# A change to a kernel

A Trainium2 kernel in raw Bass. Each change is traced through the code before it is run; then its result is given, and at the end why.

## The inputs

From the reference program:

~~~python
D_MODEL = 2048
BATCH = 1
SEQ = 256
DEPTH = 2
F32 = jnp.float32
ALPHA = (2.0 * DEPTH) ** 0.25
BETA = (8.0 * DEPTH) ** -0.25
RWKV_HEAD_DIM = 64
RWKV_DIM = D_MODEL // 2
RWKV_HEADS = RWKV_DIM // RWKV_HEAD_DIM
DECAY_LORA = 96
ICL_LORA = 96
GATE_LORA = 256
W_DECAY_SCALE = 0.606531
RWKV_GN_EPS = 64e-5
RWKV_SHIFT_COLS = 3 * RWKV_DIM + DECAY_LORA + ICL_LORA + GATE_LORA
GLA_HEADS = 4
GLA_VDIM = D_MODEL // 2
GLA_KDIM = GLA_VDIM // 2
GLA_DK = GLA_KDIM // GLA_HEADS
GLA_DV = GLA_VDIM // GLA_HEADS
GLA_GATE_LORA = 16
GLA_GATE_NORMALIZER = 16.0
GLA_CHUNK = 64
AB_IN = RWKV_SHIFT_COLS + 2 * GLA_KDIM + GLA_VDIM + GLA_GATE_LORA + GLA_VDIM
AB_OUT = RWKV_DIM + GLA_VDIM
DIFF_HEAD_DIM = 64
DIFF_V_DIM = 2 * DIFF_HEAD_DIM
DIFF_HEADS = D_MODEL // DIFF_V_DIM
DIFF_Q_DIM = DIFF_HEADS * 2 * DIFF_HEAD_DIM
DIFF_VDIM_TOT = DIFF_HEADS * DIFF_V_DIM
Q_BLOCK = 128
ROPE_THETA = 10000.0
D_FF = -(-(8 * D_MODEL) // (3 * 256)) * 256
N_EVEN = (DEPTH + 1) // 2
~~~

The reference program's inputs, by name, type and shape:

~~~text
x: float32 [1, 256, 2048]
c: float32 [1, 2048]
ada_w: float32 [2, 2, 2048, 6144]
ada_b: float32 [2, 2, 6144]
ln_g: float32 [2, 2, 2048]
ln_b: float32 [2, 2, 2048]
ffn_w_in: float32 [2, 2048, 11264]
ffn_w_out: float32 [2, 5632, 2048]
ab_w_in: float32 [1, 2048, 6608]
ab_w_out: float32 [1, 2048, 2048]
rwkv_mu: float32 [1, 3520]
rwkv_w0: float32 [1, 2, 1024]
rwkv_w_up: float32 [1, 2, 96, 1024]
rwkv_a0: float32 [1, 1024]
rwkv_a_up: float32 [1, 96, 1024]
rwkv_g_up: float32 [1, 256, 1024]
rwkv_k_k: float32 [1, 1024]
rwkv_k_a: float32 [1, 1024]
rwkv_r_k: float32 [1, 16, 64]
rwkv_gn_g: float32 [1, 1024]
rwkv_gn_b: float32 [1, 1024]
gla_gate_up: float32 [1, 2, 16, 512]
gla_gate_b: float32 [1, 2, 512]
gla_norm_g: float32 [1, 256]
diff_w_in: float32 [1, 2048, 6144]
diff_w_out: float32 [1, 2048, 2048]
diff_lambda: float32 [1, 4, 64]
diff_subln_g: float32 [1, 128]
~~~

## The kernel

This version passes the check below. Parts that the changes do not touch are left out, as marked.

~~~python
from contextlib import ExitStack
import numpy as np
import concourse.bass as bass
from concourse import mybir
ALU = mybir.AluOpType
ACT = mybir.ActivationFunctionType
F32 = mybir.dt.float32
F32R = mybir.dt.float32r
AX_X = mybir.AxisListType.X
P = 128
D = 2048
SEQ = 256
# ... lines 13 to 20 left out
PAIRS = RW // P
# ... lines 22 to 35 left out
Z = Z_OG + GH * DV
ABC = -(-Z // W)
# ... lines 38 to 44 stand in the diff
LAMBDA_INIT = 0.8 - 0.6 * float(np.exp(-0.3))
EPS = 1e-5
# ... lines 47 to 49 left out
T_GB, T_NG, T_SUB, T_C = 220, 228, 230, 231
T_ADA = 247
# ... lines 52 to 58 stand in the diff
def constants():
    c = np.zeros((P, C_N), np.float32)
    p = np.arange(P)
    c[:, C_ID:C_ID + P] = np.eye(P)
    c[:, C_ONES:C_ONES + P] = 1.0
    c[:, C_HEADS:C_HEADS + P] = (p[:, None] // HN == p[None, :] // HN)
    s, t = (p % CH)[:, None], np.arange(CH)[None, :]
    c[:, C_SCORE:C_SCORE + P] = np.concatenate([s < t, s <= t], 1)
    c[:, C_SCORE + P:C_SCORE + 2 * P] = np.concatenate([s > t, s >= t], 1)
    same = p[:, None] // CH == p[None, :] // CH
    c[:, C_GLA:C_GLA + P] = same & (p[:, None] <= p[None, :])
    c[:, C_GLA + P:C_GLA + 2 * P] = same & (p[:, None] >= p[None, :])
    for d in range(2):
        for lv in range(LEVELS):
            b = 1 << lv
            row, col = (p % CH)[:, None], np.arange(CH)[None, :]
# ... lines 75 to 82 stand in the diff
        ang = ((i * P + p).astype(np.float32)[:, None] * inv[None, :]).astype(np.float32)
        c[:, C_COS + 32 * i:C_COS + 32 * i + 32] = np.cos(ang)
        c[:, C_SIN + 32 * i:C_SIN + 32 * i + 32] = np.sin(ang)
    c[:, C_I2:C_I2 + CH] = np.eye(CH)[np.arange(P) % CH]
    c[:, C_FOLD:C_FOLD + P] = p[:, None] % 32 == p[None, :] % 32
    return c
def build_trunk(nc, x_in, c_in, ada_w, ada_b, ln_g, ln_b, ffn_w_in, ffn_w_out, ab_w_in, ab_w_out,
                rwkv_mu, rwkv_w0, rwkv_w_up, rwkv_a0, rwkv_a_up, rwkv_g_up, rwkv_k_k, rwkv_k_a,
                rwkv_r_k, rwkv_gn_g, rwkv_gn_b, gla_gate_up, gla_gate_b, gla_norm_g,
                diff_w_in, diff_w_out, diff_lambda, diff_subln_g, consts, out):
    with ExitStack() as ctx:
        def sb(name, shape, dt=F32, stack=ctx):
            return stack.enter_context(nc.sbuf_tensor("s_" + name, shape, dt))
        def sem(name):
            return ctx.enter_context(nc.semaphore(name))
        cst = sb("cst", [P, C_N])
# ... lines 99 to 129 left out
        r2 = ExitStack()
# ... lines 131 to 136 left out
        r2 = ExitStack()
        rows = sb("rows", [P, 4, P], stack=r2)
        r2.close()
        r2 = ExitStack()
# ... lines 141 to 149 left out
        R_e1 = sb("R_e1", [P, 2 * NCH * (CH + 2) + 4], stack=r2)
# ... lines 151 to 154 left out
        R_rkr = sb("R_rkr", [P, SEQ], stack=r2)
        R_GB = sb("R_GB", [P, 2, NU, P], stack=r2)
# ... lines 157 to 166 stand in the diff
        R_y = sb("R_y", [P, NCH, CH], stack=r2)
        R_yn = sb("R_yn", [P, NCH, CH], stack=r2)
        R_st = sb("R_st", [P, NCH, 6], stack=r2)
        R_mv = sb("R_mv", [P, NCH, 2], stack=r2)
        R_bonus = sb("R_bonus", [P, 3, SEQ], stack=r2)
        R_g = sb("R_g", [P, 4, SEQ], stack=r2)
        R_dec = sb("R_dec", [P, 3, NCH, 2], stack=r2)
        r2.close()
        r2 = ExitStack()
# ... lines 176 to 202 left out
        R_KR = rawf[:, 0:3 * NU * P].rearrange("p (b u n) -> p b u n", b=3, n=P)
        R_GA = rawf[:, 3 * NU * P:6 * NU * P].rearrange("p (b u n) -> p b u n", b=3, n=P)
        R_up = rawf[:, 6 * NU * P:6 * NU * P + 5 * P].rearrange("p (a n) -> p a n", n=P)
        R_lora = rawf[:, 6 * NU * P + 5 * P:6 * NU * P + 5 * P + 4 * SEQ].rearrange("p (j t) -> p j t", t=SEQ)
        R_AB = [xf[:, 8 + 4 * b:12 + 4 * b].rearrange("p k (u s n) -> p (k u) s n", s=2, n=CH) for b in range(2)]
        R_pad = R_GB[:].rearrange("p b u n -> p (b u n)")[:, 0:4 * (SEQ + 2)].rearrange("p (j t) -> p j t", t=SEQ + 2)
        e1_at = R_e1[:, 1:1 + 2 * NCH * (CH + 2)].rearrange("p (d c j) -> p d c j", d=2, j=CH + 2)[:, :, :, 0:CH]
        e1_before = R_e1[:].rearrange("p (d q) -> p d q", d=2)[:, :, 0:NCH * (CH + 2)].rearrange(
# ... lines 211 to 213 left out
        py = ctx.enter_context(nc.psum_tensor("py", [P, 2, W], F32))
        pt = ctx.enter_context(nc.psum_tensor("pt", [P, 2, W], F32))
# ... lines 216 to 234 stand in the diff
            return tile[:].rearrange("p u n -> p (u n)")
        ada_flat = ada[:].rearrange("p a b -> p (a b)")
# ... lines 237 to 249 left out
        def head_cols(j, h):
            at = BLOCKS.index((j, h // 4)) * W + h % 4 * P
            return slice(at, at + P)
        def pair_cols(j, m):
            at = BLOCKS.index((j, m // 2)) * W + m % 2 * 2 * P
            return slice(at, at + 2 * P)
# ... lines 256 to 261 left out
                       + [(q, 4, i) for i, q in enumerate((13, 14, 24, 26, 27, 37, 39, 40))]
                       + [(q, 5, i) for i, q in enumerate(range(43, 51))])
# ... lines 264 to 270 stand in the diff
        const_in = sem("const_in")
        rows_zero = sem("rows_zero")
# ... lines 273 to 328 left out
        q_done = sem("q_done")
        qc_ready = sem("qc_ready")
        first_ready = sem("first_ready")
        bonus_out = sem("bonus_out")
        vc_ready = sem("vc_ready")
# ... lines 334 to 340 stand in the diff
        ys_rstd = sem("ys_rstd")
        ybd_ready = sem("ybd_ready")
# ... lines 343 to 413 left out
        u_done = sem("u_done")
        u_ready = sem("u_ready")
        s_done = sem("s_done")
        s_ready = sem("s_ready")
# ... lines 418 to 430 left out
        def early_load(sp, n):
# ... lines 432 to 435 left out
            if g < 4:
                to = adaw[:, n % 2].rearrange("p (k c n) -> p k c n", k=2, c=2)
                src = quarters[0, :, k, 0:2, g * W:(g + 1) * W]
                for kk in range(2):
                    sp.dma_start(to[:, kk], src[:, kk]).then_inc(wide_in[n % 2], 16)
            else:
                to = adaw[:, n % 2].rearrange("p (k n) -> p k n", k=2)
                cols = slice((g - 4) * D // 2, (g - 3) * D // 2)
                sp.dma_start(to, quarters[0, :, k, 2, cols]).then_inc(wide_in[n % 2], 16)
# ... lines 445 to 450 left out
        def high(act, c, s, width=W):
            act.wait_ge(raw_in[s], c * 16 + (16 * len(JOBS) + 16))
            act.wait_ge(unit_done, c * 4 + s + 1)
            act.activation(wh[:, s % 2, :, 0:width], raw[:, s, :, 0:width], ACT.Copy).then_inc(hi_done, 1)
# ... lines 455 to 496 left out
        def early_step(dve, n):
            q, g, i = EARLY[n]
            dve.wait_ge(wide_in[n % 2], sum(32 if EARLY[m][1] < 4 else 16 for m in range(n % 2, n + 1, 2)))
            for kk in range(2):
                frm, k = adaw[:, n % 2, kk * D // 2:(kk + 1) * D // 2], 2 * i + kk
                to = wide[:, 0:D // 2] if g < 4 else wide[:, D // 2:D]
                if k == 0:
                    dve.wait_ge(ada_cols, len(JOBS) + {1: 0, 2: 1, 3: 2, 4: 0, 5: 4}[g])
                    dve.tensor_scalar(to, frm, silu_c[:, 0:1], None, ALU.mult).then_inc(ada_step, 1)
                else:
                    dve.wait_ge(ada_step, JOB_STEPS + 2 * n + kk)
                    dve.scalar_tensor_tensor(to, frm, silu_c[:, k:k + 1], to, ALU.mult, ALU.add).then_inc(ada_step, 1)
        def early_cols(pe, g):
# ... lines 510 to 513 left out
            for j in range(8):
                mm = pe.matmul(pt[:, 1, j:j + 1], wide[:, at + j * P:at + (j + 1) * P], ones[:, 0:1], start=(j == 0), stop=True,
                               skip_group_check=True)
            mm.then_inc(ada_cols, 1)
        def quarter_store(dve, s):
            def quarter(tile):
                return tile.rearrange("p (a t) -> p a t", a=2)[:, :, QK * s:QK * s + QK]
            dve.wait_ge(ada_cols, len(JOBS) + s)
            dve.tensor_tensor(quarter(ada_flat[:, 0:2 * KT]), pt[:, 1, 0:8].rearrange("p (a t) -> p a t", a=2),
                              quarter(tab[:, T_ADA:T_ADA + 2 * KT]), ALU.add).then_inc(ada_out, 1)
# ... lines 524 to 528 left out
        def row_products(pe, b):
            k = b % KT
            pe.wait_ge(wide_in[b % 2], EARLY_IN[b % 2] + 16 * (b // 2) + 16)
            if b == KT:
                pe.wait_ge(rows_out, 1)
            for j in range(4):
                mm = pe.matmul(ROWS[32 * j:32 * j + 32], silu_c[:, k:k + 1].to_broadcast((P, 32)), adaw[:, b % 2, j * W:(j + 1) * W],
                               start=(k == 0), stop=(k == KT - 1), skip_group_check=True)
            mm.then_inc(rows_done, 1)
        def rows_copy(act, m):
            act.wait_ge(rows_done, KT * m + KT)
            act.activation(wide[:, 0:W], ROWS, ACT.Copy).then_inc(rows_copied, 1)
        def rows_turn(pe, m):
            pe.wait_ge(rows_copied, m + 1)
            for j in range(4):
                mm = pe.transpose(ROWS[:, j * P:(j + 1) * P], wide[:, j * P:(j + 1) * P], ident)
            mm.then_inc(rows_turned, 1)
        def rows_store(dve, m):
            dve.wait_ge(rows_turned, m + 1)
            at = 48 + KT * m
            dve.tensor_tensor(ada_flat[:, at:at + KT].rearrange("p (j b) -> p j b", j=4),
                              ROWS.rearrange("p (b j r) -> p j b r", j=4, r=32)[:, :, :, 0],
                              tab[:, T_ADA + at:T_ADA + at + KT].rearrange("p (j b) -> p j b", j=4), ALU.add).then_inc(rows_out, 1)
# ... lines 552 to 568 left out
        def fold_cols(pe, g, n, bank=None):
# ... lines 570 to 572 left out
            pe.matmul(bank[:, 0:64], cst[:, C_FOLD:C_FOLD + P], folded[:], start=True, stop=True).then_inc(ada_cols, 1)
        def fold_store(dve, g, bank=None):
# ... lines 575 to 590 left out
        def cond_store(dve, j, bank=None):
# ... lines 592 to 596 left out
        def multiply(pe, c, s, lhs, bank, width=W, start=True, stop=True, tile0=None, k0=None,
                     free=None, groups=None, first=None, mid=None):
# ... lines 599 to 623 left out
        def project(pe, c, n, lhs, done, free, bank, width=W, call=None, between=None, ready=None, mid=None):
# ... lines 625 to 652 left out
        def turn_act(act, call, c, groups=range(0, 8)):
            shift = small[:, 16:32] if call else ada[:, 0, 0:16]
            for g in groups:
# ... lines 656 to 666 left out
                act.activation(hth[:, k - 1], htmp[:, g % 2, 0], ACT.Copy).then_inc(h_hi, 1)
# ... lines 668 to 734 left out
        def split_act(act, call):
            for g in range(KT // 2):
                act.activation(hth[:, 2 * g:2 * g + 2], xf[:, 2 * g:2 * g + 2], ACT.Copy).then_inc(split_hi, 1)
# ... lines 738 to 742 left out
        def gate_pe(pe, n, g, bank, late=False):
# ... lines 744 to 756 left out
        def gate_act(act, n, g, bank):
            act.wait_ge(gate_mm, n * 4 + g + 1)
            act.activation(gate_bc[:, g * W:(g + 1) * W], bank, ACT.Copy, bias=1.0).then_inc(gate_out, 1)
# ... lines 760 to 827 left out
        def out_act(act, c0, n0, n, ahead=0):
            end_load(act, n)
            for q in range(4):
                for s in range(4):
                    if q or s >= ahead:
                        high(act, c0 + q, s)
                    if q and s == 0:
                        act.wait_ge(pa_done, n0 + q)
                        act.activation(ysum[:, 0, (q - 1) * W:q * W], pa[:, 0], ACT.Copy).then_inc(pa_free, 1)
                        act.wait_ge(unit_done, (c0 + q) * 4 + 2)
                        act.activation(ysum[:, 1, (q - 1) * W:q * W], pa[:, 1], ACT.Copy).then_inc(pa_free, 1)
# ... lines 839 to 905 left out
        def ffn_act(act, c0, f, n_pa, n):
# ... lines 907 to 919 left out
            def turned(g, to=guh):
                act.wait_ge(gu_turned, g + 1)
                act.activation(to[:, 0:2].rearrange("p k t -> p (k t)"), pt[:, 0], ACT.Copy)
                act.activation(to[:, 2:4].rearrange("p k t -> p (k t)"), pb[:, 0], ACT.Copy).then_inc(guh_ready, 1)
# ... lines 924 to 1107 left out
        def _(sp):
            sp.dma_start(cst[:], consts).then_inc(const_in, 16)
# ... lines 1110 to 1162 left out
        def _(pool):
# ... lines 1164 to 1177 left out
            def gla_norm(h):
# ... lines 1179 to 1183 left out
                pool.tensor_tensor(small[:, 32:34], small[:, 28:30], half_neg.to_broadcast((P, NT)), ALU.pow).then_inc(g_rstd, 1)
# ... lines 1185 to 1221 left out
        def _(act):
            act.wait_ge(tab_turned, 1)
            act.activation(tab[:], pa[:, 0, 0:T_N], ACT.Copy).then_inc(tab_copied, 1)
# ... lines 1225 to 1236 left out
            for q in range(FIRST_UNITS):
# ... lines 1238 to 1242 left out
                act.activation(part, bank, ACT.Copy).then_inc(z0_out, 1)
                if ABC <= q + 2 < FIRST_UNITS:
                    part, bank = front_part(q + 2)
                    act.wait_ge(z0_out, q + 1)
                    act.activation(bank, part, ACT.Copy).then_inc(z0_seeded, 1)
                if q + 2 < FIRST_UNITS:
                    rounded(q + 2)
                if s == 0:
                    act.wait_ge(unit_done, q + 3)
                    act.activation(z[:, 1, c * W:c * W + width_of(c)], first_bank(q)[:, 1, 0:width_of(c)],
                                   ACT.Copy).then_inc(z1_out, 1)
# ... lines 1254 to 1256 left out
            act.activation(R_pad[:, 2:4, 1:1 + SEQ], py[:, 1].rearrange("p (j t) -> p j t", t=SEQ),
                           ACT.Copy).then_inc(lora_padded, 1)
# ... lines 1259 to 1288 left out
            def rates(n):
# ... lines 1290 to 1295 left out
                act.activation(R_g[:, n % 4], P1[:, SEQ:W], ACT.Copy).then_inc(up_act, 1)
# ... lines 1297 to 1307 left out
            def exps(n):
# ... lines 1309 to 1311 left out
                if n > 2:
                    act.wait_ge(s_ready, 3 * (n - 2))
# ... lines 1314 to 1316 left out
                act.activation(R_dec[:, n % 3, :, 0], e1_at[:, 0, :, CH - 1], ACT.Copy)
                act.activation(R_dec[:, n % 3, ::-1, 1], e1_at[:, 1, :, 0], ACT.Copy).then_inc(exps_ready, 1)
            def turned_ab(t, part):
                act.wait_ge(ab_turned, 2 * t + part + 1)
                bank = (P2, P3)[part]
                act.activation(R_AT[:, t % 2, part * NCH:(part + 1) * NCH].rearrange("p u s n -> p (u s n)"), bank,
                               ACT.Copy).then_inc(abt_ready, 1)
            def turned_v(t):
# ... lines 1325 to 1339 stand in the diff
            def chain_u(c, i):
                act.wait_ge(u_done, 4 * c + i + 1)
                act.activation(R_U[:, i:NU - i:NU - 1 - 2 * i], C1[:, 2 * CH:4 * CH].rearrange("p (d n) -> p d n", n=CH),
                               ACT.Copy, scale=-1.0).then_inc(u_ready, 1)
            def output(c):
# ... lines 1345 to 1347 left out
                act.activation(flat(R_y), C1[:, SEQ:W], ACT.Copy).then_inc(y_ready, 1)
            def gla_gate_act():
                act.wait_ge(gg_turned, 1)
                act.activation(L_gg[0:GLORA], P1[0:GLORA, 0:SEQ], ACT.Copy).then_inc(gg_ready, 1)
# ... lines 1352 to 1358 left out
            def gla_qk(h):
# ... lines 1360 to 1362 left out
                act.activation(L_qk[:, h].rearrange("p j t -> p (j t)"), G_qk[h], ACT.Copy).then_inc(g_qk, 1)
# ... lines 1364 to 1374 left out
            def gla_kdt(h):
                act.wait_ge(g_kdt_done, h + 1)
                act.activation(L_kdt[:, h % 2].rearrange("p d i n -> p (d i n)"), G_kdt, ACT.Copy).then_inc(g_kdt, 1)
# ... lines 1378 to 1391 left out
            def split_high(g):
                if g >= 4:
                    act.wait_ge(head_done, g - 3)
                elif g == 0:
                    act.wait_ge(tail_done, PAIRS)
                act.activation(hth[:, 2 * g:2 * g + 2], xf[:, 2 * g:2 * g + 2], ACT.Copy).then_inc(split_hi, 1)
# ... lines 1398 to 1400 left out
            for t in range(-2, PAIRS + 1):
                c, n, m = t - 1, t + 1, t + 2
                lev, chain, front = 0 <= t < PAIRS, 0 <= c < PAIRS, 0 <= n < PAIRS
                if chain:
# ... lines 1405 to 1412 stand in the diff
                    gla_qk(2)
                if chain:
# ... lines 1415 to 1418 left out
                if front:
# ... lines 1420 to 1424 left out
                if front:
# ... lines 1426 to 1428 left out
                if lev:
                    level_v(t, 2)
# ... lines 1431 to 1436 left out
                if front:
# ... lines 1438 to 1440 left out
                if lev:
# ... lines 1442 to 1447 stand in the diff
                    norm_exp(n)
# ... lines 1449 to 1451 left out
                if front:
# ... lines 1453 to 1455 left out
                if lev and t < PAIRS - 1:
                    turned_ab(t, 0)
                if lev:
                    level_v(t, 4)
# ... lines 1460 to 1462 left out
                if chain:
# ... lines 1464 to 1471 stand in the diff
                    turned_v(t)
                if t == PAIRS - 1:
                    turned_ab(t, 1)
                if lev:
                    last_w(t)
# ... lines 1477 to 1484 left out
                if t == PAIRS:
# ... lines 1486 to 1493 stand in the diff
            for h in range(GH):
# ... lines 1495 to 1523 left out
            def evicted(b, i):
# ... lines 1525 to 1532 left out
                act.activation(qkv[:, i, b * W:(b + 1) * W], pa[:, i], ACT.Copy).then_inc(pa_free, 1)
            def out_evicted(q, i):
# ... lines 1535 to 1539 left out
                act.activation(ysum[:, i, q * W:(q + 1) * W], (py if q == 1 else pa)[:, i], ACT.Copy).then_inc(pa_free, 1)
            def turned_qk(h):
# ... lines 1542 to 1544 left out
                act.activation(A_qkT[:, h % 2].rearrange("p j t -> p (j t)"), pt[:, 0], ACT.Copy).then_inc(at_T, 1)
# ... lines 1546 to 1555 left out
            def turned_p(m):
# ... lines 1557 to 1560 left out
                act.activation(A_pT[:, 1].rearrange("p k t -> p (k t)"), at_pair_bank(m), ACT.Copy).then_inc(at_pT, 1)
# ... lines 1562 to 1570 left out
            def high_group(g):
# ... lines 1572 to 1574 left out
                act.activation(hth[:, 4 * g:4 * g + 4].rearrange("p j (i t) -> p j i t", t=P), src, ACT.Copy).then_inc(at_hi, 1)
# ... lines 1576 to 1616 left out
        def _(dve):
# ... lines 1618 to 1661 left out
            pad4 = R_pad
# ... lines 1663 to 1696 left out
            def clamp(n):
                dve.wait_ge(ss_done, n + 1)
                dve.tensor_scalar(R_rn[:], P3[:, 0:SEQ], 65536e-24, None, ALU.max).then_inc(ss_clamped, 1)
# ... lines 1700 to 1727 left out
            def masked(p, part):
                d = part % 2
                mask = cst[:, C_SCORE + d * P:C_SCORE + (d + 1) * P].unsqueeze(1).to_broadcast((P, NCH, P))
                bank = (P2, P3, P2, P1)[part]
                to = R_GA[:, p % 3] if part < 2 else R_GB[:, p % 2]
                dve.wait_ge(scores_done, 4 * p + part + 1)
                dve.tensor_tensor(to[:, d * NCH:(d + 1) * NCH], bank.rearrange("p (c n) -> p c n", n=P), mask,
                                  ALU.mult).then_inc(g_ready, 1)
# ... lines 1736 to 1753 stand in the diff
                fresh = C2[:, 0:2 * CH].rearrange("p (d n) -> p d n", n=CH)
                if i:
# ... lines 1756 to 1758 left out
                dve.tensor_tensor(R_S[:, i], fresh, dec, ALU.mult).then_inc(s_ready, 1)
            def bonus(n):
                dve.wait_ge(bonus_done, n + 1)
                dve.tensor_tensor(R_bonus[:, n % 3], C2[:, SEQ:W], R_v[:, n % 2], ALU.mult).then_inc(bonus_out, 1)
            def moments(c):
                dve.wait_ge(y_ready, c + 1)
                for k in range(NCH):
                    dve.bn_stats(R_st[:, k], R_y[:, k])
                dve.drain()
                for k in range(NCH):
# ... lines 1769 to 1819 left out
            def attended(h):
                dve.wait_ge(g_att, h + 1)
                for d in range(2):
                    mask = cst[:, C_GLA + d * P:C_GLA + (d + 1) * P].unsqueeze(1).to_broadcast((P, NT, P))
# ... lines 1824 to 1856 left out
            for t in range(-2, PAIRS + 2):
                c, n, p = t - 1, t + 1, t - 2
                lev, chain, front, tail = 0 <= t < PAIRS, 0 <= c < PAIRS, 0 <= n < PAIRS, 0 <= p < PAIRS
# ... lines 1860 to 1874 left out
                if lev:
                    level_t(t, 1)
                    level_q(t, 2)
# ... lines 1878 to 1882 left out
                if front:
# ... lines 1884 to 1887 left out
                if lev and not gla:
# ... lines 1889 to 1891 left out
                if chain and not gla:
                    state(c, 1)
# ... lines 1894 to 1901 stand in the diff
                    masked(t, 3)
                if front:
# ... lines 1904 to 1906 left out
                if lev:
                    level_t(t, 3)
                    level_q(t, 4)
                if front:
                    unit_keys(n)
                    factors(n)
                if lev:
                    level_t(t, 4)
                    level_q(t, 5)
                if front:
# ... lines 1917 to 1922 left out
                if front:
                    bonus(n)
                if t == PAIRS:
# ... lines 1926 to 1931 stand in the diff
                if h:
                    states(h)
# ... lines 1934 to 2004 left out
            def scaled(m):
                dve.wait_ge(at_oT, m + 1)
                to = qkv[:, :, pair_cols(1, m)].rearrange("p i (j t) -> p j i t", t=P)
# ... lines 2008 to 2090 left out
        def _(pe):
# ... lines 2092 to 2103 left out
            def first_unit(q):
# ... lines 2105 to 2109 left out
                for i in range(NT):
# ... lines 2111 to 2116 left out
                    for k in range(UK):
# ... lines 2118 to 2121 left out
                        pe.matmul(o, a_hi, w_lo, start=False, stop=False, skip_group_check=seeded)
                        mm = pe.matmul(o, a_lo, w_hi, start=False, stop=k == UK - 1, skip_group_check=seeded)
# ... lines 2124 to 2138 left out
            for j, (a, b) in enumerate(((Z_WD, Z_AD), (Z_AD, Z_GD), (Z_GD, Z_GD + P), (Z_GD + P, Z_Q))):
                for i in range(NT):
# ... lines 2141 to 2146 stand in the diff
                    mm = pe.matmul(out_[r], lhs[r], rhs[r], start=start, stop=True, skip_group_check=True)
                return mm
            def unit(bank, u, width=CH):
                return bank[:, u * width:(u + 1) * width]
            def z_turn(m):
# ... lines 2152 to 2156 left out
                for j in range(3):
                    for i in range(NT):
                        bank = P1 if j < 2 else P2
# ... lines 2160 to 2175 left out
            def head_sums(n, c):
# ... lines 2177 to 2181 left out
                if c >= 0:
# ... lines 2183 to 2186 left out
                    if c == PAIRS - 1:
                        pe.wait_ge(s_ready, 3 * PAIRS)
# ... lines 2189 to 2192 left out
                if n < PAIRS:
                    pe.wait_ge(sq_ready, n + 1)
                    pe.matmul(P3[:, 0:SEQ], heads1, R_sq[:], start=True, stop=True).then_inc(ss_done, 1)
            def scores(p, part):
# ... lines 2197 to 2213 left out
                for k in range(NCH):
                    u = d * NCH + k
                    mm = two(unit(bank, k, P), R_AB[p % 2][:, u, part // 2], R_KR[:, p % 3, u], start=(k == 0))
                mm.then_inc(scores_done, 1)
            def turn_ab(t, part):
# ... lines 2219 to 2224 left out
                bank = (P2, P3)[part]
                for k in range(NCH):
                    for a in range(2):
                        mm = two(unit(bank, 2 * k + a), R_AB[t % 2][:, part * NCH + k, a], eye2, start=(k == 0 and a == 0))
                mm.then_inc(ab_turned, 1)
            def turn_v(t):
                pe.wait_ge(g_ready, 4 * t + 4)
                for k in range(NCH):
                    mm = two(unit(P1, k), R_v[:, t % 2, k * CH:(k + 1) * CH], eye2, start=(k == 0))
# ... lines 2234 to 2261 stand in the diff
            def chain_x(c, i):
                if i == 0:
# ... lines 2264 to 2267 left out
                for d, k, u in chunks(i):
                    mm = two(unit(C1, d), R_GB[:, c % 2, u, 0:CH], R_VV[:, c % 2, k], start=(d == 0))
                if i:
                    pe.wait_ge(s_ready, 3 * c + i)
                    for d, k, u in chunks(i):
                        mm = two(unit(C1, d), R_KR[:, c % 3, u, 0:CH], R_S[:, i - 1, d])
                mm.then_inc(x_done, 1)
# ... lines 2275 to 2283 stand in the diff
                    pe.wait_ge(abt_ready, 2 * c + 2)
                    pe.wait_ge(bonus_out, min(c + 2, PAIRS))
                pe.wait_ge(u_ready, 4 * c + i + 1)
                for d, k, u in chunks(i):
                    two(unit(C2, d), R_AT[:, c % 2, u, 1], R_VV[:, c % 2, k], start=(d == 0))
                    mm = two(unit(C2, d), R_AT[:, c % 2, u, 0], R_U[:, u])
                mm.then_inc(s_done, 1)
            def outputs(c):
                pe.wait_ge(u_ready, 4 * c + 4)
                for i in range(NCH):
                    for d, k, u in chunks(i):
                        o = unit(C1, NCH + k)
                        two(o, R_GB[:, c % 2, u, CH:P], R_VV[:, c % 2, k], start=(i == 0 and d == 0))
                        mm = two(o, R_GA[:, c % 3, u, CH:P], R_U[:, u])
                        if i:
                            mm = two(o, R_KR[:, c % 3, u, CH:P], R_S[:, i - 1, d])
                mm.then_inc(y_done, 1)
            def bonus(n):
                pe.wait_ge(q_ready, n + 1)
                if n > 1:
                    pe.wait_ge(s_ready, 3 * (n - 1))
                pe.matmul(C2[:, SEQ:W], heads1, R_rkr[:], start=True, stop=True).then_inc(bonus_done, 1)
            def gla_low():
                pe.wait_ge(uv_ready, PAIRS - 1)
                for i in range(NT):
                    mm = pe.transpose(P1[0:GLORA, i * P:(i + 1) * P], z[:, i, Z_GG:Z_OG], ident)
                mm.then_inc(gg_turned, 1)
            def gla_gate(h):
# ... lines 2312 to 2315 left out
                elif h == 2:
                    pe.wait_ge(g_ready, 4 * PAIRS - 2)
                elif h == 3:
                    pe.wait_ge(g_logit, 1)
                for d in range(2):
                    mm = pe.matmul(G_gate[h][:, d * SEQ:(d + 1) * SEQ], L_up[0:GLORA, d, h * DK:(h + 1) * DK],
                                   L_gg[0:GLORA], start=True, stop=True)
# ... lines 2323 to 2329 stand in the diff
                    pe.wait_ge(g_qk, 1)
                else:
                    pe.wait_ge(abt_ready, 2 * PAIRS - 1)
                for j in range(2):
                    for i in range(NT):
                        at = Z_Q + (j * GH + h) * DK
                        mm = pe.transpose(G_qk[h][:, j * SEQ + i * P:j * SEQ + (i + 1) * P], z[:, i, at:at + DK], ident)
                mm.then_inc(g_turned, 1)
            def gla_scores(h):
# ... lines 2339 to 2343 left out
                for d in range(2):
                    for i in range(NT):
                        ts_ = slice(i * P, (i + 1) * P)
# ... lines 2347 to 2369 left out
            def gla_inner(h):
# ... lines 2371 to 2378 left out
                for i in range(NT):
                    for d in range(2):
                        pe.matmul(G_out[h % 2][:, i * DV:(i + 1) * DV], L_att[:, h % 2, d, i], z[:, i, at:at + DV],
                                  start=(i == 0 and d == 0), stop=True, skip_group_check=True)
            def gla_cross(h):
                pe.wait_ge(g_states, h + 1)
                for d in range(2):
                    for i in range(1, NCH):
                        c = i if d == 0 else NCH - 1 - i
                        mm = pe.matmul(G_out[h % 2][c % 2 * CH:c % 2 * CH + CH, c // 2 * DV:c // 2 * DV + DV],
                                       L_qb[:, h % 2, d, c * CH:(c + 1) * CH], L_S[:, d, i - 1], start=False, stop=True,
                                       skip_group_check=True)
                mm.then_inc(g_o, 1)
            def gla_turn_out(h):
# ... lines 2393 to 2397 left out
                for j in range(2):
                    for i in range(NT):
                        mm = pe.transpose(G_turn[:, j * SEQ + i * P:j * SEQ + (i + 1) * P],
# ... lines 2401 to 2419 stand in the diff
                gla = t == PAIRS - 1
                c, n, m = t - 1, t + 1, t + 2
                lev, chain, front = 0 <= t < PAIRS, 0 <= c < PAIRS, 0 <= n < PAIRS
                if lev:
                    level_q(t, 1)
# ... lines 2425 to 2430 left out
                if front:
                    up_rates(n)
                if lev:
                    level_v(t, 1)
# ... lines 2435 to 2444 left out
                if lev and not gla:
                    scores(t, 2)
                if lev:
                    level_q(t, 2)
                if chain:
                    chain_x(c, 1)
                if lev:
# ... lines 2452 to 2457 stand in the diff
                    chain_u(c, 1)
                if gla:
# ... lines 2460 to 2464 left out
                if lev and not gla:
                    scores(t, 3)
                if lev:
                    level_q(t, 3)
                if chain:
                    chain_x(c, 2)
                if lev:
# ... lines 2472 to 2489 left out
                if lev:
                    level_q(t, 4)
                if chain:
                    chain_x(c, 3)
                if lev:
                    rows_at(t, 2)
                if lev and not gla:
                    turn_v(t)
                if lev:
                    level_v(t, 4)
# ... lines 2500 to 2505 left out
                if gla:
                    turn_ab(t, 0)
# ... lines 2508 to 2519 stand in the diff
                if chain:
                    outputs(c)
                if front:
                    bonus(n)
# ... lines 2524 to 2532 stand in the diff
                    gla_inner(h)
# ... lines 2534 to 2654 left out
~~~

## The check

Each version is built for the chip and then run in the instruction-level simulator with its race detector on. The run must end, and the outputs must be finite and agree with the reference within bounds. A version can fail by a data race, a semaphore race, a deadlock, NaN or inf, wrong values, a read of memory that it has not written, or a refusal by the build. The simulator fills memory that was never written with NaN and refuses most reads of bytes that still belong to an earlier tile.

## Change 1, to the kernel above

~~~diff
--- before.py
+++ after.py
@@ -38,7 +38,8 @@
 CH = 64
 NCH = SEQ // CH
 NU = 2 * NCH
-LEVELS = 6
+LEVELS = 5
+HB = 32
 DH = 16
 ALPHA = (2.0 * 2) ** 0.25
 DECAY = 0.606531
@@ -52,7 +53,7 @@
 T_N = T_ADA + 192
 TABS = (0, 128, 247, 343, 439)
 C_ID, C_ONES, C_HEADS, C_SCORE, C_GLA, C_LEVEL, C_RESET, C_COS, C_SIN = (
-    0, 128, 256, 384, 640, 896, 896 + 2 * LEVELS * CH, 896 + 2 * LEVELS * CH + SEQ, 896 + 2 * LEVELS * CH + SEQ + 64)
+    0, 128, 256, 384, 640, 896, 896 + 2 * CH + 8 * HB, 896 + 2 * CH + 8 * HB + SEQ, 896 + 2 * CH + 8 * HB + SEQ + 64)
 C_I2 = C_SIN + 64
 C_FOLD = C_I2 + CH
 C_N = C_FOLD + P
@@ -75,8 +76,11 @@
             if d != (lv > 0):
                 row, col = CH - 1 - row, CH - 1 - col
             m = (row // (2 * b) == col // (2 * b)) & (row // b % 2 == 0) & (col // b % 2 == 1)
-            at = C_LEVEL + (d * LEVELS + lv) * CH
-            c[:, at:at + CH] = -1.0 * m
+            if lv == 0:
+                c[:, C_LEVEL + d * CH:C_LEVEL + (d + 1) * CH] = -1.0 * m
+            else:
+                at = C_LEVEL + 2 * CH + (d * 4 + lv - 1) * HB
+                c[:, at:at + HB] = -1.0 * np.where((p % CH // HB == 0)[:, None], m[:, 0:HB], m[:, HB:CH])
     c[:, C_RESET:C_RESET + SEQ] = (np.arange(SEQ) % CH != 0)
     inv = (10000.0 ** (-np.arange(0, 64, 2, dtype=np.float32) / 64)).astype(np.float32)
     for i in range(NT):
@@ -157,10 +161,11 @@
         R_AT = sb("R_AT", [P, 2, NU, 2, CH], stack=r2)
         R_VV = sb("R_VV", [P, 2, NCH, CH], stack=r2)
         R_C0 = sb("R_C0", [P, NU, CH], stack=r2)
-        R_W = sb("R_W", [P, NU, CH], stack=r2)
-        R_V = sb("R_V", [P, NU, CH], stack=r2)
-        R_Q = sb("R_Q", [P, NU, CH], stack=r2)
-        R_WF = sb("R_WF", [P, NU, CH], stack=r2)
+        R_W = sb("R_W", [P, NU, HB], stack=r2)
+        R_V = sb("R_V", [P, NU, HB], stack=r2)
+        R_Q = sb("R_Q", [P, NU, HB], stack=r2)
+        R_WF = sb("R_WF", [P, 2, NU, HB], stack=r2)
+        R_F = sb("R_F", [P, 2, NU, HB], stack=r2)
         R_U = sb("R_U", [P, NU, CH], stack=r2)
         R_S = sb("R_S", [P, NCH - 1, 2, CH], stack=r2)
         R_X = sb("R_X", [P, 2, CH], stack=r2)
@@ -216,19 +221,22 @@
         L1, L2, ROWS = py[:, 0], pt[:, 0], pa[:, 0]
         C1, C2 = pb[:, 0], pb[:, 1]
         P1, P2, P3 = py[:, 1], pt[:, 1], pa[:, 1]
-        G_gate, G_qk = (P2, P1, P3, P2), (L1, L2, L1, P2)
+        G_gate, G_qk = (P2, P1, P3, P2), (L2, L1, L2, P2)
         G_att, G_kdt, G_out, G_turn = py[:, 0], pa[:, 0], (py[:, 1], pb[:, 0]), pb[:, 1]
         G_kv = {(0, 0): pt[:, 0, 0:DV], (0, 2): pt[:, 0, DV:2 * DV], (0, 1): pt[:, 1, 0:DV], (1, 3): pt[:, 1, DV:2 * DV],
                 (1, 2): pa[:, 0, 0:DV], (1, 1): pa[:, 1, 0:DV]}
         ident = cst[:, C_ID:C_ID + P]
         ones = cst[:, C_ONES:C_ONES + P]
         heads1 = cst[:, C_HEADS:C_HEADS + P]
-        level_masks = cst[:, C_LEVEL:C_LEVEL + 2 * LEVELS * CH].rearrange("p (d l n) -> p d l n", d=2, l=LEVELS)
+        pair_mask = cst[:, C_LEVEL:C_LEVEL + 2 * CH].rearrange("p (d n) -> p d n", d=2)
+        level_masks = cst[:, C_LEVEL + 2 * CH:C_LEVEL + 2 * CH + 8 * HB].rearrange("p (d l n) -> p d l n", d=2, l=4)
         eye2 = cst[:, C_I2:C_I2 + CH]
-        def level_mask(lv):
-            return level_masks[:, :, lv].unsqueeze(2).to_broadcast((P, 2, NCH, CH))
-        def by_chunk(flat_):
-            return flat_.rearrange("p (d c n) -> p d c n", d=2, n=CH)
+        eye4 = cst[:, C_FOLD:C_FOLD + HB]
+        L1Q, L1C, L1F, L2V = L1[:, 0:NU * HB], L1[:, 0:NCH * HB], L1[:, NU * HB:2 * NU * HB], L2[:, 0:NU * HB]
+        def quad(h, b):
+            return slice((2 * h + b) * HB, (2 * h + b + 1) * HB)
+        def quarter(bank, u):
+            return bank[:, u * HB:(u + 1) * HB]
         def both(row):
             return row.rearrange("p (c n) -> p c n", n=CH).unsqueeze(1).to_broadcast((P, 2, NCH, CH))
         def flat(tile):
@@ -264,7 +272,7 @@
         EARLY_AT = [q for q, g, i in EARLY]
         EARLY_IN = [sum(32 if g < 4 else 16 for q, g, i in EARLY[slot::2]) for slot in range(2)]
         ROW_LOADS = 32
-        ROWS_IN = {-2: 2, -1: 6, 0: 4, 1: 4, 2: 2, 3: 4, 4: 4, 5: 4, 6: 2}
+        ROWS_IN = {-2: 2, -1: 2, 0: 4, 1: 4, 2: 4, 3: 2, 4: 4, 5: 4, 6: 4, 7: 2}
         PART_STEPS = JOB_STEPS + 2 * len(EARLY) - 48
         PART_IN = [n + 16 * (ROW_LOADS // 2) - 16 * 24 for n in EARLY_IN]
         FIRST_JOBS = len(JOBS) + 5 - 3
@@ -334,7 +342,7 @@
         v_done = sem("v_done")
         w_done = sem("w_done")
         wt_ready = sem("wt_ready")
-        ws_ready = sem("ws_ready")
+        v_seeded = sem("v_seeded")
         wf_ready = sem("wf_ready")
         tail_done = sem("tail_done")
         ys_var = sem("ys_var")
@@ -1325,15 +1333,15 @@
                 act.wait_ge(v_turned, t + 1)
                 act.activation(R_VV[:, t % 2].rearrange("p c n -> p (c n)"), P1[:, 0:SEQ], ACT.Copy).then_inc(uv_ready, 1)
             def level_v(t, lv):
-                act.wait_ge(v_done, 5 * t + lv + 1)
-                act.activation(flat(R_V), L2, ACT.Copy).then_inc(vc_ready, 1)
-            def last_seed(t):
-                act.wait_ge(wt_ready, 4 * t + 4)
-                act.wait_ge(vc_ready, 5 * t + 5)
-                act.activation(L2, flat(R_W), ACT.Copy).then_inc(ws_ready, 1)
+                act.wait_ge(v_done, 4 * t + lv)
+                act.activation(flat(R_V), L2V, ACT.Copy).then_inc(vc_ready, 1)
+            def seed(n):
+                act.wait_ge(first_ready, n + 1)
+                act.wait_ge(vc_ready, 4 * n)
+                act.activation(L2V, flat(R_V), ACT.Copy).then_inc(v_seeded, 1)
             def last_w(t):
                 act.wait_ge(w_done, t + 1)
-                act.activation(flat(R_WF), L2, ACT.Copy).then_inc(wf_ready, 1)
+                act.activation(R_F[:, t % 2].rearrange("p u n -> p (u n)"), L1F, ACT.Copy).then_inc(wf_ready, 1)
             def chain_x(c, i):
                 act.wait_ge(x_done, 4 * c + i + 1)
                 act.activation(flat(R_X), C1[:, 0:2 * CH], ACT.Copy).then_inc(xs_ready, 1)
@@ -1405,8 +1413,8 @@
                     chain_x(c, 0)
                 if t == PAIRS - 1:
                     gla_gate_act()
-                if t in (2, PAIRS - 1):
-                    rows_copy(act, 0 if t == 2 else 1)
+                if t == 3:
+                    rows_copy(act, 0)
                 if lev:
                     level_v(t, 1)
                 if t == PAIRS:
@@ -1442,6 +1450,8 @@
                     level_v(t, 3)
                 if t == PAIRS:
                     gla_kdt(0)
+                if t == PAIRS - 1:
+                    rows_copy(act, 1)
                 if chain:
                     chain_u(c, 2)
                 if front:
@@ -1464,8 +1474,6 @@
                     chain_u(c, 3)
                 if lev and t < PAIRS - 1:
                     turned_ab(t, 1)
-                if lev:
-                    last_seed(t)
                 if t == PAIRS - 1:
                     turned_ab(t, 0)
                 if lev:
@@ -1486,8 +1494,8 @@
                     gla_exps(3)
                 if m < PAIRS:
                     z_copy(m)
-                if front:
-                    level_v(n, 0)
+                if front and n:
+                    seed(n)
                 if m < PAIRS:
                     z_own(m)
                     decays(m)
@@ -1736,18 +1744,32 @@
             def first(n):
                 dve.drain()
                 dve.tensor_tensor(R_C0[:].rearrange("p (d c) n -> p d c n", d=2),
-                                  R_GA[:, n % 3, :, 0:CH].rearrange("p (d c) n -> p d c n", d=2), level_mask(0), ALU.mult)
+                                  R_GA[:, n % 3, :, 0:CH].rearrange("p (d c) n -> p d c n", d=2),
+                                  pair_mask.unsqueeze(2).to_broadcast((P, 2, NCH, CH)), ALU.mult)
                 dve.drain()
                 if n:
                     dve.wait_ge(w_done, n)
-                dve.tensor_tensor(R_W[:], R_C0[:], eye2.unsqueeze(1).to_broadcast((P, NU, CH)), ALU.add).then_inc(first_ready, 1)
+                dve.tensor_tensor(R_W[:], R_C0[:, :, 0:HB], R_C0[:, :, HB:CH], ALU.add)
+                dve.drain()
+                dve.tensor_tensor(R_W[:], R_W[:], eye4.unsqueeze(1).to_broadcast((P, NU, HB)), ALU.add)
+                dve.drain()
+                dve.transpose(flat(R_V), flat(R_W)).then_inc(first_ready, 1)
             def level_q(t, lv):
                 dve.wait_ge(q_done, 5 * t + lv)
-                dve.tensor_tensor(R_Q[:].rearrange("p (d c) n -> p d c n", d=2), by_chunk(L1), level_mask(lv),
-                                  ALU.mult).then_inc(qc_ready, 1)
+                if lv == LEVELS:
+                    dve.tensor_scalar(R_Q[:, 0:NCH].rearrange("p k n -> p (k n)"), L1C, -1.0, None, ALU.mult).then_inc(qc_ready, 1)
+                    return
+                mask = level_masks[:, :, lv - 1].unsqueeze(2).to_broadcast((P, 2, NCH, HB))
+                dve.tensor_tensor(R_Q[:].rearrange("p (d c) n -> p d c n", d=2),
+                                  L1Q.rearrange("p (d c n) -> p d c n", d=2, n=HB), mask, ALU.mult).then_inc(qc_ready, 1)
             def level_t(t, lv):
-                dve.wait_ge(vc_ready, 5 * t + lv + 1)
-                dve.transpose(flat(R_W), flat(R_V)).then_inc(wt_ready, 1)
+                dve.wait_ge(vc_ready, 4 * t + lv)
+                to = flat(R_W)
+                if lv == LEVELS - 1:
+                    to = R_WF[:, t % 2].rearrange("p u n -> p (u n)")
+                    if t > 1:
+                        dve.wait_ge(u_done, 4 * (t - 1))
+                dve.transpose(to, flat(R_V)).then_inc(wt_ready, 1)
             def state(c, i):
                 dec = R_dec[:, c % 3, i].unsqueeze(2).to_broadcast((P, 2, CH))
                 dve.wait_ge(s_done, 3 * c + i + 1)
@@ -1894,8 +1916,8 @@
                 if lev:
                     level_t(t, 2)
                     level_q(t, 3)
-                if t in (2, PAIRS - 1):
-                    rows_store(dve, 0 if t == 2 else 1)
+                if t == 3:
+                    rows_store(dve, 0)
                 if gla:
                     masked(t, 2)
                 if lev:
@@ -1926,6 +1948,8 @@
                     attended(0)
                     prods(1)
                     states(0)
+                if t == PAIRS - 1:
+                    rows_store(dve, 1)
                 if chain:
                     moments(c)
             for h in range(GH):
@@ -2141,6 +2165,8 @@
                     at = (j % 2) * SEQ + i * P
                     mm = pe.transpose(py[0:b - a, j // 2, at:at + P], z[:, i, a:b], ident)
             mm.then_inc(lora_turned, 1)
+            row_products(pe, 0)
+            row_products(pe, 1)
             pe.wait_ge(lora_ready, 3)
             def two(out_, lhs, rhs, start=False):
                 for r in (slice(0, CH), slice(CH, P)):
@@ -2234,28 +2260,56 @@
                 mm.then_inc(v_turned, 1)
             def first(n):
                 pe.wait_ge(first_ready, n + 1)
-                if n:
-                    pe.wait_ge(wf_ready, n)
                 for u in range(NU):
-                    mm = two(unit(L2, u), R_W[:, u], eye2, start=(u == 0))
-                mm.then_inc(v_done, 1)
+                    for g in range(4):
+                        r = slice(g * HB, (g + 1) * HB)
+                        mm = pe.matmul(quarter(L2V, u)[r], R_W[r, u], eye4[r], start=(u == 0), stop=True, skip_group_check=True)
+                mm.then_inc(v_seeded, 1)
             def level_q(t, lv):
-                pe.wait_ge(vc_ready, 5 * t + lv)
+                if lv == 1:
+                    pe.wait_ge(first_ready, t + 1)
+                    pe.wait_ge(wf_ready, t)
+                else:
+                    pe.wait_ge(vc_ready, 4 * t + lv - 1)
                 for u in range(NU):
-                    mm = two(unit(L1, u), R_GA[:, t % 3, u, 0:CH], R_V[:, u], start=(u == 0))
+                    for g in range(4):
+                        r, b = slice(g * HB, (g + 1) * HB), g % 2
+                        mm = pe.matmul(quarter(L1Q, u)[r], R_GA[r, t % 3, u, b * HB:(b + 1) * HB], R_V[r, u], start=(u == 0), stop=True,
+                                       skip_group_check=True)
                 mm.then_inc(q_done, 1)
             def level_v(t, lv):
                 pe.wait_ge(qc_ready, 5 * t + lv)
-                if lv > 1:
+                if lv == 1:
+                    pe.wait_ge(v_seeded, t + 1)
+                else:
                     pe.wait_ge(wt_ready, 4 * t + lv - 1)
                 for u in range(NU):
-                    mm = two(unit(L2, u), R_W[:, u], R_Q[:, u])
+                    for g in range(4):
+                        r = slice(g * HB, (g + 1) * HB)
+                        mm = pe.matmul(quarter(L2V, u)[r], R_W[r, u], R_Q[r, u], start=False, stop=True, skip_group_check=True)
                 mm.then_inc(v_done, 1)
-            def last_w(t):
+            def across(k):
+                for d in range(2):
+                    for h in range(2):
+                        yield d * NCH + k, h, quad(h, 1 - d), quad(h, d), 1 - d
+            def cross_q(t):
+                pe.wait_ge(vc_ready, 4 * t + 4)
+                for k in range(NCH):
+                    for u, h, r, c, b in across(k):
+                        mm = pe.matmul(quarter(L1C, k)[r], R_GA[c, t % 3, u, b * HB:(b + 1) * HB], R_V[c, u], start=(k == 0), stop=True,
+                                       skip_group_check=True)
+                mm.then_inc(q_done, 1)
+            def own_w(t):
+                for k in range(NCH):
+                    for u, h, r, c, b in across(k):
+                        pe.matmul(quarter(L1F, u)[r], R_V[r, u], eye4[r], start=(k == 0), stop=True, skip_group_check=True)
+            def cross_w(t):
                 pe.wait_ge(qc_ready, 5 * t + 5)
-                pe.wait_ge(ws_ready, t + 1)
-                for u in range(NU):
-                    mm = two(unit(L2, u), R_Q[:, u], R_W[:, u])
+                pe.wait_ge(wt_ready, 4 * t + 4)
+                own_w(t)
+                for k in range(NCH):
+                    for u, h, r, c, b in across(k):
+                        mm = pe.matmul(quarter(L1F, u)[c], R_Q[r, k], R_WF[r, t % 2, u], start=False, stop=True, skip_group_check=True)
                 mm.then_inc(w_done, 1)
             def chunks(i):
                 return (0, i, i), (1, NCH - 1 - i, 2 * NCH - 1 - i)
@@ -2275,9 +2329,15 @@
             def chain_u(c, i):
                 if i == 0:
                     pe.wait_ge(wf_ready, c + 1)
+                    pe.wait_ge(wt_ready, 4 * c + 4)
                 pe.wait_ge(xs_ready, 4 * c + i + 1)
                 for d, k, u in chunks(i):
-                    mm = two(unit(C1, 2 + d), R_WF[:, u], R_X[:, d], start=(d == 0))
+                    for h in range(2):
+                        both_, own = slice(h * CH, (h + 1) * CH), quad(h, d)
+                        to = unit(C1, 2 + d)
+                        pe.matmul(to[quad(h, 1 - d)], R_F[both_, c % 2, u], R_X[both_, d], start=(d == 0), stop=True,
+                                  skip_group_check=True)
+                        mm = pe.matmul(to[own], R_WF[own, c % 2, u], R_X[own, d], start=(d == 0), stop=True, skip_group_check=True)
                 mm.then_inc(u_done, 1)
             def chain_s(c, i):
                 if i == 0:
@@ -2323,7 +2383,7 @@
                 mm.then_inc(g_gate, 1)
             def gla_turn(h):
                 if h == 0:
-                    pe.wait_ge(qc_ready, 5 * PAIRS)
+                    pe.wait_ge(vc_ready, 4 * PAIRS)
                 elif h == 1:
                     pe.wait_ge(wf_ready, PAIRS)
                 elif h == 2:
@@ -2401,19 +2461,17 @@
                                           L_o[:, h % 2, i, j * P:(j + 1) * P], ident)
                 mm.then_inc(g_oT, 1)
             def rows_at(t, at):
-                if t not in ROWS_IN:
-                    if t == PAIRS - 1 and at == 1:
-                        rows_turn(pe, 1)
-                    return
                 b = sum(ROWS_IN[i] for i in range(-2, t))
-                if t < 0:
-                    mine = range(ROWS_IN[t]) if at == 3 else ()
-                elif t == 2:
+                if t == 3:
                     if at == 0:
                         rows_turn(pe, 0)
                     mine = (at - 2,) if at >= 2 else ()
+                elif t == PAIRS - 1:
+                    if at == 3:
+                        rows_turn(pe, 1)
+                    mine = (at,) if at < ROWS_IN[t] else ()
                 else:
-                    mine = (at,) if at < ROWS_IN[t] else ()
+                    mine = (at,)
                 for i in mine:
                     row_products(pe, b + i)
             for t in range(-2, PAIRS + 1):
@@ -2452,6 +2510,9 @@
                     rows_at(t, 0)
                 if n >= 0 and not gla:
                     head_sums(n, t - 2)
+                if n == 0:
+                    row_products(pe, 2)
+                    row_products(pe, 3)
                 if lev:
                     level_v(t, 2)
                 if chain:
@@ -2508,12 +2569,12 @@
                     turn_v(t)
                     turn_ab(t, 1)
                 if lev:
-                    level_q(t, 5)
+                    cross_q(t)
                 if front:
                     scores(n, 0)
                     scores(n, 1)
                 if lev:
-                    last_w(t)
+                    cross_w(t)
                 if gla:
                     gla_turn(0)
                     gla_turn(1)
@@ -2524,9 +2585,9 @@
                 if m < PAIRS:
                     z_turn(m)
                     up_decays(m)
-                if t < PAIRS:
+                if lev:
                     rows_at(t, 3)
-                if front:
+                if n == 0:
                     first(n)
             for h in range(GH):
                 if h:
~~~

### Trace

1. The hunks, in order.
- Constants: LEVELS 6→5, HB=32. The mask area becomes 2*64+8*32=384 columns, with half-wide masks for lv 1..4.
- Buffers: R_W, R_V and R_Q become [P,8,32]. R_WF and the new R_F become [P,2,8,32].
- Banks: G_qk swaps L1 and L2. L1Q, L1C, L1F and L2V are views; quad, quarter and eye4 are new.
- ROWS_IN: new counts.
- Semaphores: ws_ready out, v_seeded in; vc_ready and v_done run at 4 per pair.
- ACT: level_v, seed and last_w change; rows_copy moves to t=3 and later in t=7.
- DVE: first, level_q and level_t change; rows_store moves.
- PE: row_products 0,1 before the loop and 2,3 at n=0. first, level_q, level_v, cross_q, own_w, cross_w, chain_u, gla_turn and rows_at change.

2. Masks. For p%64<32 the stored mask is m[:,0:32], else m[:,32:64]. With b=2..16 the pairs stay inside 32-blocks, so nothing is lost. Storage index (d*4+lv-1)*32 matches the "(d l n)" view read at lv-1. b=1 keeps full width in pair_mask. eye4 is C_FOLD columns 0:32, where p%32==n: an identity in each quadrant.

3. Is DVE `first` sound? R_C0 is non-zero only in a row's own half, so adding the halves gives the diagonal block. Each dependent step has `dve.drain()` between. `dve.transpose(flat(R_V), flat(R_W))` works in 32x32 blocks, as the Trainium skill's VectorE page says; block (quadrant, u) is exactly one, so R_V=W^T. The writes to R_W and R_V follow `wait_ge(w_done, n)`, after cross_w(n-1) has read R_V. ACT's seed reads R_V after first_ready n+1.

4. Seeding PSUM. For n=0, PE `first` starts at u=0 in each of four quadrants and sets bits for columns 0:256 of pt bank 0. For n≥1, ACT copies R_V into L2V and PE adds with start=False. Could the bits be clear? The PSUM page says ACT writes leave bits alone. No printed matmul with start touches L2 between pairs (ROWS is pa, P2 is pt bank 1), so the bits stay set and the addition holds. v_seeded comes to 1 from PE, then one from ACT per n. ACT's second increment needs first_ready 2, hence w_done 1, which follows PE's wait for 1. No ambiguity.

5. Counts at t=0: ACT gives vc_ready 1..4 on v_done 1..4. DVE level_t waits 1..4 and gives wt_ready 1..4. PE level_q lv=2..4 waits vc 1..3, cross_q waits 4, and q_done reaches 5. At t=3 the ranges are vc 13..16 and qc 16..20; at t=7, vc 29..32 and qc 36..40. All line up. R_V is overwritten by ACT only after v_done, which follows level_q's read on PE. DVE's transpose read precedes it because level_v waits wt_ready for lv>1. level_q(t,1) waits wf_ready t, so last_w has left the L1 bank before a start clears it.

6. Cross level. For d=0, c=quad(h,0), r=quad(h,1), b=1: GA rows c, columns r, the upper triangle s<t. For d=1 all is mirrored. L1C[r,k]=G^T V_c; R_Q=-L1C. F[c]=Q^T W_r=-W_c G W_r, F[r]=V_r^T=W_r. The two directions use opposite quadrants, so four quarters hold all eight units. chain_u forms U_r from both rows of F and U_c from R_WF: the product by the full 64x64 matrix.

7. Bits in L1F: own_w's starts all fall at k=0, one per quadrant (1,3 for d=0; 0,2 for d=1), before any other column is written. Cross products then hit clear bits at (c,u) and overwrite. qc_ready 5t+5 shows that DVE has left L1C, which shares the bank. In chain_u both quadrants start at d=0, and unit 3 is then overwritten on clear bits.

8. Row tiles: own_w for d=1 writes quadrant 0 from rows 0-31, while cross for d=0 writes quadrant 0 from rows 32-63 of the same bank, with no wait between. The Trainium skill's PSUM page lists TensorE writes from different row tiles into one bank and quadrant as a possible collision. Both are on the PE queue, where the TensorE page has MATMULs start and complete in program order. This is a chip hazard; whether the check models it between instructions of one engine is not printed. It stays a residual risk.

9. Double buffers. R_WF[t%2] at t=2 waits u_done 4, the end of chain_u(0,3); at t=7 it waits 24, the end of pair 5. cross_w's older reads lie behind w_done. R_F[t%2] is written after w_done t+1, and chain_u(t-2) precedes that on PE. Both close.

10. Row products. Sum 2+2+4+4+4+2+4+4+4+2=32. Before t=3 there are 16, so rows_turn(0) finds rows_done 16. b=16 waits rows_out 1, from DVE after level_q(3,3); PE asks for it only after level_q(3,4), so there is no circle. At t=7, b=30,31 run at points 0 and 1, and the turn at point 3. ACT copies after level_v(7,3), and DVE stores at the end of the trip. Pre-loop products 0,1 write pa bank 0 ahead of the lora_ready wait. Whether the last ACT read of pa is waited for rests in left-out lines 2124-2138. The lines that free pa bank 0 for G_kdt are also left out.

11. Does dropping PE's wait on the level-0 copy expose P1 to up_rates? At t=-1 up_rates(0) runs with no level call ahead of it, yet follows z_turn(0), so its protection cannot come from that wait. GLA: gla_turn(0) now takes L2 after vc_ready 32, turn(1) takes L1 after wf_ready 8, turn(2) takes L2 after g_qk 1. Each names the last reader. G_kv in pt bank 0 needs L_kdt, and ACT's gla_kdt(0) comes after gla_qk(2).

12. Legality: bases 0/32/64/96 are the allowed tile positions, and all matmul outputs are PSUM fp32. SBUF: the four 512-float tiles (2048 floats) become 3*256+2*512=1792, and the constants shrink by 384. No space question.

13. Weighing: the algebra, bits and counts close. The riskiest new access is start=False onto an ACT-written seed, closed by the bits first(0) sets and by v_seeded. Residual risks are the early pa products and the row-tile order. The forecast is a pass.

Verdict before the run: it passes the check (chance of passing: 73 in 100).

### Result

The version failed with a data race.

~~~text
PsumBankConflict: PSUM bank conflict (core 0): PE WRITE(py) and the earlier PE WRITE(py) both use PSUM bank 4, partitions 0-31, and nothing orders them: the earlier instruction is PE instruction #1800 and engine PE is only synchronized with PE instructions through #1769. PSUM collision: two Tensor Engine matmuls from different row tiles (stationary operands at SBUF partitions 0 and 32, tiling mode 32x32) write the same PSUM bank quadrant (partitions 0-31 and 0-31) without ordering. The PE array runs different row tiles of one tiling mode concurrently; on trn2 this is NRT error 1004 (PSUM_COLLISION) at 4 or more fp32 columns per matmul and silently wrong sums at 1-2 columns.
Prior Instruction I-9366 :  PE Matmult out=[dt.float32@py_set+480:[[1024, 32], [1, 32]]] in=[dt.float32@s_cst_set+1728:[[1856, 32], [1, 32]], dt.float32@s_R_V_set+224:[[256, 32], [1, 32]]] start_tensor_calc=False stop_tensor_calc=True tile_size=(32, 32) tile_position=(0, 0) 
Current Instruction I-9368 :  PE Matmult out=[dt.float32@py_set+256:[[1024, 32], [1, 32]]] in=[dt.float32@s_R_WF_set+16384:[[512, 32], [1, 32]], dt.float32@s_R_Q_set+8192:[[256, 32], [1, 32]]] start_tensor_calc=False stop_tensor_calc=True tile_size=(32, 32) tile_position=(32, 0) 
~~~

## Trying a fix

Step 8 found this. `py_set+480` is `own_w`'s unit 7, row tile 0; `py_set+256` is `cross_w`'s unit 0, row tile 32. Both write bank 4, partitions 0-31. Queue order does not serve between different row tiles of one tiling mode in one bank and quadrant; a completion wait can separate the two passes.

~~~diff
--- before.py
+++ after.py
@@ -344,4 +344,5 @@
         wt_ready = sem("wt_ready")
         v_seeded = sem("v_seeded")
+        w_owned = sem("w_owned")
         wf_ready = sem("wf_ready")
         tail_done = sem("tail_done")
@@ -2303,9 +2304,11 @@
                 for k in range(NCH):
                     for u, h, r, c, b in across(k):
-                        pe.matmul(quarter(L1F, u)[r], R_V[r, u], eye4[r], start=(k == 0), stop=True, skip_group_check=True)
+                        mm = pe.matmul(quarter(L1F, u)[r], R_V[r, u], eye4[r], start=(k == 0), stop=True, skip_group_check=True)
+                mm.then_inc(w_owned, 1)
             def cross_w(t):
                 pe.wait_ge(qc_ready, 5 * t + 5)
                 pe.wait_ge(wt_ready, 4 * t + 4)
                 own_w(t)
+                pe.wait_ge(w_owned, t + 1)
                 for k in range(NCH):
                     for u, h, r, c, b in across(k):
~~~

`own_w` runs once per pair, so `w_owned` reaches t + 1 on its last matmul, before any cross product; the wait depends only on earlier PE work. `cross_q` is already separated by `qc_ready`. The new semaphore takes one more of the 256 on the core, of which some are reserved. The main remaining risk is `chain_u`, where 64-row and 32-row tiles write one quadrant of C1: those are different tiling modes, which the message does not name. The later GLA banks are also untested. Chance of passing: 77 in 100.

The patched version passed the check.

The run confirms the cure in the check: with `w_owned` on the last own matmul and a wait before the cross products, the check reports no conflict; the patched version was not run on a chip. The wait gives up the overlap of the two passes, nothing else of the change. The pass covers `chain_u` too, where 64-row and 32-row tiles write one quadrant of C1, but does not prove that place on a chip.

## Why change 1 failed

The deciding rule is in the message and in the Trainium skill's PSUM page: software must order writes from different row tiles of one tiling mode into one bank and quadrant. The page measured error 1004 at four or more fp32 columns; these write 32, so a run on a chip is exposed to that error. Before the change, `two` sent stationary rows 0-63 and 64-127 each to their own output partitions, so its products gave no quadrant two row tiles.

The trace in hindsight. Step 8 went wrong after finding the exact place. It noted that quadrant 0 is written from rows 0-31 and from rows 32-63 "with no wait between", then cited that "MATMULs start and complete in program order". It called the place a chip hazard, but left open whether the check models it and kept it as a "residual risk". Starting and completing in order does not keep the writes apart in time: the TensorE page shows matmuls of different row tiles overlapping, about 4 ns apart at the start. With no wait between the writes, "a possible collision" understated that.

The place of `own_w(t)` after both waits, and r against c in `across`, made the overlap visible for all four quadrants. Step 13 then named the ACT-written seed as the riskiest new access and forecast a pass. Steps 6 and 7 have the algebra and the written bits right, which the pass of the patched version bears out, but neither looks at which row tile makes each write.

To carry over. When a matmul rewrite sends more than one row tile to a bank and quadrant, list the row tile of every write there. Between such writes from different row tiles of one tiling mode, require a wait that follows the completion of the earlier write, directly or through another engine, or an explicit drain, since PE program order does not suffice.
